# Hymba layer: LRU and retention branches, gated FFN, final RMSNorm

A Trainium2 kernel in Tile, and a series of changes to it. Each change is traced through the code, then its result is given.

The kernel runs a list `program` of steps; before each step weight halves are loaded up to three ahead, and `tick` after each step calls what `defer` has put off. Weights and activations are split into a high and a low float32r part, and TensorE sums three products of them in PSUM, in four `pmm` and four `paux` banks. An FFN or down `block` works on quads of 256 rows by 1024 columns: most take eight products into c11, c12, c21 and c22, and summed quads take seven, four of them into p1, p5, p6 and p7. VectorE and ScalarE evacuate the banks, and they and GpSimd gate, normalise and scan, with most intermediate tiles sharing the tag `act`. Order comes from the recorded tile accesses, and each tag's slots are given out in the order in which the code first writes its tiles.

## The inputs

The reference program's inputs, by name, type and shape:

~~~text
x: float32 [1, 256, 2048]
ln1_w: float32 [1, 2048]
w_in: float32 [1, 2048, 6144]
conv_w: float32 [1, 4, 1024]
conv_b: float32 [1, 1024]
gate_a_w: float32 [1, 8, 128, 128]
gate_a_b: float32 [1, 1024]
gate_x_w: float32 [1, 8, 128, 128]
gate_x_b: float32 [1, 1024]
lru_lambda: float32 [1, 1024]
ret_gn_w: float32 [1, 1024]
w_out: float32 [1, 2048, 2048]
ln2_w: float32 [1, 2048]
w_ffn_gate: float32 [1, 2048, 5632]
w_ffn_up: float32 [1, 2048, 5632]
w_ffn_down: float32 [1, 5632, 2048]
final_norm_w: float32 [2048]
~~~

## The kernel

This version passes the check below.

~~~python
import math
from contextlib import ExitStack
import concourse.bass as bass
import concourse.tile as tile
from concourse import mybir
from concourse._compat import with_exitstack
F32 = mybir.dt.float32
F32R = mybir.dt.float32r
AF = mybir.ActivationFunctionType
ALU = mybir.AluOpType
PSUM = bass.MemoryType.PSUM
P = 128
D = 2048
S = 256
KT = D // P
DFF = 5632
FT = DFF // P
NLRU = 8
NH = 8
EPS = 1e-6
TINY = 1e-30
C_LN1, C_LN2, C_CW, C_CB, C_BA, C_BX, C_LAM, C_GN = 0, 16, 32, 64, 72, 80, 88, 96
N_SMALL = 104
SUMMED = (2, 4)
SUMMED_DOWN = (2, 6, 10, 14, 18)
@with_exitstack
def tile_hymba_layer(ctx: ExitStack, tc: tile.TileContext, A: dict, out: bass.AP):
    nc = tc.nc
    v, act, pool, pe = nc.vector, nc.scalar, nc.gpsimd, nc.tensor
    cpool = ctx.enter_context(tc.tile_pool(name="consts", bufs=1))
    apool = ctx.enter_context(tc.tile_pool(name="acts", bufs=58))
    xpool = ctx.enter_context(tc.tile_pool(name="resid", bufs=10))
    rpool = ctx.enter_context(tc.tile_pool(name="raw", bufs=5))
    wpool = ctx.enter_context(tc.tile_pool(name="split", bufs=4))
    early = ctx.enter_context(ExitStack())
    epool = early.enter_context(tc.tile_pool(name="conv", bufs=2))
    tpool = early.enter_context(tc.tile_pool(name="tmp", bufs=8))
    late = []
    pmm = ctx.enter_context(tc.tile_pool(name="pmm", bufs=4, space=PSUM))
    paux = ctx.enter_context(tc.tile_pool(name="paux", bufs=4, space=PSUM))
    counter = [0]
    def nm(s):
        counter[0] += 1
        return f"{s}_{counter[0]}"
    def act_tile(name, dt=F32):
        return apool.tile([P, 512], dt, tag="act", name=nm(name))
    def late_tile(name, dt=F32):
        return late[0].tile([P, 512], dt, tag="late", name=nm(name))
    def tmp(name):
        return tpool.tile([P, S], F32, tag="tmp", name=nm(name))
    def bank(name):
        return pmm.tile([P, 512], F32, tag="mm", name=nm(name))
    def aux(name):
        return paux.tile([P, 512], F32, tag="aux", name=nm(name))
    xt = []
    for i in range(KT // 2):
        xt.append(xpool.tile([P, 512], F32, tag="xh", name=f"x_{i}"))
    small = cpool.tile([P, N_SMALL], F32, name="small")
    def xs(k):
        return xt[k // 2][:, (k % 2) * S : (k % 2) * S + S]
    ident = cpool.tile([P, P], F32, name="ident")
    ones = cpool.tile([P, P], F32, name="ones")
    eps_t = cpool.tile([P, 1], F32, name="eps_t")
    v.memset(ones, 1.0)
    v.memset(eps_t, EPS)
    warm = cpool.tile([P, 1], F32, name="warm")
    act.activation(out=warm, in_=eps_t, func=AF.Tanh)
    ps_warm = aux("warm")
    for _ in range(9):
        pe.matmul(ps_warm[:, :P], ones, ones, start=True, stop=True)
    def col(c):
        return small[:, c : c + 1]
    def split(dst_h, dst_l, src):
        act.copy(out=dst_h, in_=src)
        v.tensor_tensor(out=dst_l, in0=src, in1=dst_h.bitcast(F32), op=ALU.subtract)
    class Unit:
        def __init__(self, src, pieces=1, before=None, after=None):
            self.src, self.pieces, self.before, self.after = src, pieces, before, after
            self.h, self.l = [], []
        def load(self, j):
            raw = rpool.tile([P, 1024], F32, tag="raw", name=nm("raw"))
            h = wpool.tile([P, 1024], F32R, tag="wh", name=nm("wh"))
            l = wpool.tile([P, 1024], F32R, tag="wl", name=nm("wl"))
            n = 1024 // self.pieces
            for p in range(self.pieces):
                o = p * n
                nc.sync.dma_start(out=raw[:, o : o + n], in_=self.src[:, j * 1024 + o : j * 1024 + o + n])
                if self.before:
                    self.before(j * self.pieces + p)
            for p in range(self.pieces):
                o = p * n
                split(h[:, o : o + n], l[:, o : o + n], raw[:, o : o + n])
                if self.after:
                    self.after(j * self.pieces + p)
            self.h.append(h)
            self.l.append(l)
        def part(self, k, w, c0, cw):
            o = k * w + c0
            j, o = o // 1024, o % 1024
            return self.h[j][:, o : o + cw], self.l[j][:, o : o + cw]
    halfway = []
    program = []
    def mm_fm(ps, wh, wl, hl, first, last):
        pe.matmul(ps, wh, hl, start=first, stop=False)
        pe.matmul(ps[:, :S], wl, hl[:, :S], start=False, stop=last)
    def mm_fm1(ps, wh, wl, hl, first, last):
        pe.matmul(ps, wh, hl[:, :S], start=first, stop=False)
        pe.matmul(ps, wh, hl[:, S:], start=False, stop=False)
        pe.matmul(ps, wl, hl[:, :S], start=False, stop=last)
    def mm_tm(ps, hl, t, wh, wl, first, last):
        if isinstance(hl, tuple):
            h, l, o = hl
            ah, al = h[:, o + t * P : o + t * P + P], l[:, o + t * P : o + t * P + P]
        else:
            ah, al = hl[:, t * P : t * P + P], hl[:, S + t * P : S + t * P + P]
        pe.matmul(ps, ah, wh, start=first, stop=False)
        pe.matmul(ps, ah, wl, start=False, stop=False)
        pe.matmul(ps, al, wh, start=False, stop=last)
    def halves(ps, dst):
        act.copy(out=dst, in_=ps[:, S : 2 * S])
        v.tensor_tensor(out=dst, in0=ps[:, :S], in1=dst, op=ALU.add)
    def fm_tile(unit, acts, order, post, one=False, room=bank):
        def run():
            ps = room("fm")
            for n, k in enumerate(order):
                if n == 8 and halfway:
                    halfway.pop()()
                wh, wl = unit.part(k, P, 0, P)
                if one:
                    mm_fm1(ps[:, :S], wh, wl, acts[k], n == 0, n == len(order) - 1)
                else:
                    mm_fm(ps, wh, wl, acts[k], n == 0, n == len(order) - 1)
            post(ps)
        program.append(([unit], run))
    def tm_block(units, acts, post, together=1, split=()):
        pieces = [(0, 0, 512)] + [(1, c0, cw) for c0, cw in split or [(0, 512)]]
        ps = {}
        def mm(unit, i, k, piece):
            t, c0, cw = piece
            wh, wl = unit.part(k, 512, c0, cw)
            first, last = i == 0 and k == 0, i == len(units) - 1 and k == 3
            mm_tm(ps[piece][:, c0 : c0 + cw], acts(4 * i + k), t, wh, wl, first, last)
        def chunk(first, group):
            def run():
                if first == 0:
                    for piece in pieces:
                        ps[piece] = bank("tm")
                its = [(unit, first + n, k) for n, unit in enumerate(group) for k in range(4)]
                if first + len(group) < len(units):
                    for it in its:
                        for piece in pieces:
                            mm(*it, piece)
                    return
                for piece in pieces:
                    for it in its:
                        mm(*it, piece)
                    t, c0, cw = piece
                    post(t, ps[piece], c0, cw)
            return run
        n = len(units) - together
        for i in range(n):
            program.append(([units[i]], chunk(i, [units[i]])))
        program.append((units[n:], chunk(n, units[n:])))
    later = []
    def defer(steps, f):
        later.append([steps, f])
    def tick():
        due = []
        for e in later:
            e[0] -= 1
        due = [e for e in later if e[0] <= 0]
        for e in due:
            later.remove(e)
        for e in due:
            e[1]()
    def rsqrt_small(dst, var, scale, n):
        t0 = cpool.tile([P, n], F32, name=nm("rs0"))
        t1 = cpool.tile([P, n], F32, name=nm("rs1"))
        act.activation(out=t1, in_=var, func=AF.Sqrt, scale=scale, bias=eps_t)
        v.tensor_scalar(out=t0, in0=var, scalar1=scale, scalar2=EPS, op0=ALU.mult, op1=ALU.add)
        v.reciprocal(out=t1, in_=t1)
        v.tensor_tensor(out=t0, in0=t0, in1=t1, op=ALU.mult)
        v.tensor_tensor(out=t0, in0=t0, in1=t1, op=ALU.mult)
        v.tensor_scalar(out=t0, in0=t0, scalar1=-0.5, scalar2=1.5, op0=ALU.mult, op1=ALU.add)
        v.tensor_tensor(out=dst, in0=t0, in1=t1, op=ALU.mult)
    def rms_scale(sumsq, r_tok, r_bc, then=None):
        ps = aux("rms")
        for t in range(2):
            pe.matmul(ps[:, 2 * t : 2 * t + 2], sumsq[:, t * P : t * P + P], ones[:, 0:2], start=True, stop=True)
        rsqrt_small(r_tok, ps[:, 0:4:2], 1.0 / D, 2)
        dg = tmp("diag")
        for t in range(2):
            v.tensor_scalar(
                out=dg[:, t * P : t * P + P], in0=ident, scalar1=r_tok[:, t : t + 1], scalar2=None, op0=ALU.mult
            )
        def spread():
            ps2 = aux("rmsb")
            pe.matmul(ps2[:, :S], ones, dg, start=True, stop=True)
            act.copy(out=r_bc, in_=ps2[:, :S])
            if then:
                then()
        halfway.append(spread)
    r1_tok = cpool.tile([P, 2], F32, name="r1_tok")
    r1 = cpool.tile([P, S], F32, name="r1")
    r2_tok = cpool.tile([P, 2], F32, name="r2_tok")
    sumsq = cpool.tile([P, 512], F32, name="sumsq")
    u = [None] * KT
    def make_u(k):
        hl = act_tile("u", F32R)
        act.activation(out=hl[:, :S], in_=xs(k), func=AF.Copy, scale=col(C_LN1 + k))
        v.scalar_tensor_tensor(
            out=hl[:, S:], in0=xs(k), scalar=col(C_LN1 + k), in1=hl[:, :S].bitcast(F32),
            op0=ALU.mult, op1=ALU.subtract,
        )
        u[k] = hl
        if k == 1:
            act.activation(out=sumsq, in_=xt[0], func=AF.Square)
        elif k % 2:
            sq = act_tile("sq")
            act.activation(out=sq, in_=xt[k // 2], func=AF.Square)
            pool.tensor_tensor(out=sumsq, in0=sumsq, in1=sq, op=ALU.add)
        if k == KT - 1:
            pool.tensor_tensor(out=sumsq[:, :S], in0=sumsq[:, :S], in1=sumsq[:, S:], op=ALU.add)
    gw = [None] * 4
    c2 = cpool.tile([P, NLRU], F32, name="c2")
    xcs = [None] * NLRU
    xc = [None] * 4
    tt = [None] * 4
    iu = [None] * 4
    hs = [None] * 4
    def pair(lst, n, name):
        if lst[n // 2] is None:
            lst[n // 2] = act_tile(name)
        return lst[n // 2][:, (n % 2) * S : (n % 2) * S + S]
    def load_gates():
        for i in range(4):
            raw = act_tile("gw")
            nc.sync.dma_start(out=raw, in_=A["gates"][i])
            gw[i] = (act_tile("gh", F32R), act_tile("gl", F32R))
            split(gw[i][0], gw[i][1], raw)
    def lru_decay():
        lam = small[:, C_LAM : C_LAM + NLRU]
        n8 = [P, NLRU]
        al, e, q, s, p = (cpool.tile(n8, F32, name=nm("lam")) for _ in range(5))
        v.scalar_tensor_tensor(out=al, in0=lam, scalar=-1.0, in1=lam, op0=ALU.mult, op1=ALU.max)
        act.activation(out=e, in_=al, func=AF.Tanh, scale=1.0 / 16.0)
        v.tensor_scalar(out=q, in0=e, scalar1=1.0, scalar2=None, op0=ALU.add)
        v.reciprocal(out=q, in_=q)
        v.scalar_tensor_tensor(out=e, in0=e, scalar=1.0, in1=q, op0=ALU.subtract, op1=ALU.mult)
        for _ in range(3):
            v.tensor_tensor(out=e, in0=e, in1=e, op=ALU.mult)
        v.tensor_scalar(out=q, in0=e, scalar1=2.0, scalar2=None, op0=ALU.add)
        v.reciprocal(out=q, in_=q)
        v.tensor_tensor(out=q, in0=q, in1=e, op=ALU.mult)
        v.tensor_tensor(out=s, in0=q, in1=q, op=ALU.mult)
        v.tensor_scalar(out=p, in0=s, scalar1=1.0 / 19.0, scalar2=None, op0=ALU.mult)
        for m in range(8, 0, -1):
            v.scalar_tensor_tensor(out=p, in0=p, scalar=1.0 / (2 * m + 1), in1=s, op0=ALU.add, op1=ALU.mult)
        v.scalar_tensor_tensor(out=p, in0=p, scalar=1.0, in1=q, op0=ALU.add, op1=ALU.mult)
        v.tensor_scalar(out=al, in0=lam, scalar1=-1.0, scalar2=0.0, op0=ALU.mult, op1=ALU.max)
        v.scalar_tensor_tensor(out=p, in0=p, scalar=2.0, in1=al, op0=ALU.mult, op1=ALU.add)
        v.tensor_scalar(out=c2, in0=p, scalar1=4.0, scalar2=None, op0=ALU.mult)
    def lru_in(n, ps):
        xe = epool.tile([P, 260], F32, tag="xe", name=nm("xe"))
        pool.memset(xe[:, 0:3], 0.0)
        v.tensor_tensor(out=xe[:, 3 : 3 + S], in0=ps[:, :S], in1=r1, op=ALU.mult)
        c = pair(xc, n, "xc")
        act.activation(out=c, in_=xe[:, 0:S], func=AF.Identity, scale=col(C_CW + n), bias=col(C_CB + n))
        for tap in range(1, 4):
            v.scalar_tensor_tensor(
                out=c, in0=xe[:, tap : tap + S], scalar=col(C_CW + 8 * tap + n), in1=c, op0=ALU.mult, op1=ALU.add
            )
        xcs[n] = act_tile("xcs", F32R)
        split(xcs[n][:, :S], xcs[n][:, S:], c)
    def lru_gate(n):
        c = pair(xc, n, "xc")
        ps = aux("gate")
        for g in range(2):
            wh, wl = (w[:, (n % 2) * 256 + g * P : (n % 2) * 256 + g * P + P] for w in gw[n // 2])
            mm_fm1(ps[:, g * S : g * S + S], wh, wl, xcs[n], True, True)
        r, i = tmp("r"), tmp("i")
        act.activation(out=r, in_=ps[:, :S], func=AF.Sigmoid, bias=col(C_BA + n))
        act.activation(out=i, in_=ps[:, S:], func=AF.Sigmoid, bias=col(C_BX + n))
        t = pair(tt, n, "tt")
        act.activation(out=t, in_=r, func=AF.Tanh, scale=c2[:, n : n + 1])
        v.tensor_scalar(out=t, in0=t, scalar1=TINY, scalar2=None, op0=ALU.max)
        pool.tensor_tensor(out=pair(iu, n, "iu"), in0=i, in1=c, op=ALU.mult)
    root = [None] * 4
    def lru_roots():
        for i in range(4):
            root[i] = act_tile("root")
            act.activation(out=root[i], in_=tt[i], func=AF.Sqrt)
    def lru_scan(n):
        t, s = pair(tt, n, "tt"), pair(root, n, "root")
        p, a, b = tmp("p"), tmp("a"), tmp("b")
        v.scalar_tensor_tensor(out=p, in0=t, scalar=1.0, in1=s, op0=ALU.add, op1=ALU.mult)
        v.reciprocal(out=p, in_=p)
        v.scalar_tensor_tensor(out=a, in0=t, scalar=1.0, in1=s, op0=ALU.subtract, op1=ALU.mult)
        v.scalar_tensor_tensor(out=a, in0=a, scalar=-1.0, in1=p, op0=ALU.mult, op1=ALU.mult)
        act.activation(out=b, in_=s, func=AF.Square)
        v.tensor_tensor(out=b, in0=b, in1=t, op=ALU.add)
        v.tensor_tensor(out=b, in0=b, in1=p, op=ALU.mult)
        v.tensor_tensor(out=b, in0=b, in1=pair(iu, n, "iu"), op=ALU.mult)
        v.tensor_tensor_scan(out=pair(hs, n, "hs"), data0=a, data1=b, initial=0.0, op0=ALU.mult, op1=ALU.add)
    y = [None] * KT
    def lru_out(n, ps):
        g, q = tmp("g"), tmp("q")
        v.tensor_tensor(out=g, in0=ps[:, :S], in1=r1, op=ALU.mult)
        act.activation(out=q, in_=g, func=AF.Square, scale=math.sqrt(0.044715))
        v.scalar_tensor_tensor(out=q, in0=q, scalar=1.0, in1=g, op0=ALU.add, op1=ALU.mult)
        act.activation(out=q, in_=q, func=AF.Tanh, scale=math.sqrt(2.0 / math.pi))
        v.scalar_tensor_tensor(out=g, in0=q, scalar=1.0, in1=g, op0=ALU.add, op1=ALU.mult)
        v.scalar_tensor_tensor(out=g, in0=g, scalar=0.5, in1=pair(hs, n, "hs"), op0=ALU.mult, op1=ALU.mult)
        hl = act_tile("y", F32R)
        split(hl[:, :S], hl[:, S:], g)
        y[n] = hl
    trig = [None]
    cr = cpool.tile([P, S], F32, name="cr")
    sr = cpool.tile([P, S], F32, name="sr")
    decay = [None] * NH
    qk = {}
    vv = [None] * 4
    sg = [None] * 4
    oo = [None] * 4
    def load_ret():
        for h in range(NH):
            decay[h] = act_tile("decay")
            pool.dma_start(out=decay[h][:, :384], in_=A["decay"][h])
    def rope_tables():
        pool.tensor_tensor(out=cr, in0=trig[0][:, :S], in1=r1, op=ALU.mult)
        pool.tensor_tensor(out=sr, in0=trig[0][:, S:], in1=r1, op=ALU.mult)
    half = {}
    def qk_half(which, j, e, ps):
        t = tmp("qk")
        halves(ps, t)
        half[(which, j, e)] = t
        if e == 1:
            a, b = half.pop((which, j, 0)), t
            o = act_tile("rope")
            m, n = tmp("m"), tmp("n")
            pool.tensor_tensor(out=m, in0=b, in1=sr, op=ALU.mult)
            pool.tensor_tensor(out=n, in0=a, in1=sr, op=ALU.mult)
            v.tensor_tensor(out=a, in0=a, in1=cr, op=ALU.mult)
            v.tensor_tensor(out=b, in0=b, in1=cr, op=ALU.mult)
            for g in range(2):
                rows, cs = slice(64 * g, 64 * g + 64), slice(S * g, S * g + S)
                v.tensor_tensor(out=o[0:64, cs], in0=a[rows, :], in1=m[rows, :], op=ALU.subtract)
                v.tensor_tensor(out=o[64:128, cs], in0=b[rows, :], in1=n[rows, :], op=ALU.add)
            qk[(which, j)] = o
    def v_out(c, t, ps):
        vv[2 * t + c] = act_tile("v")
        act.activation(out=vv[2 * t + c], in_=ps, func=AF.Copy, scale=r1_tok[:, t : t + 1])
    def rg_out(c, t, ps):
        g, s = act_tile("rg"), act_tile("sg")
        act.activation(out=g, in_=ps, func=AF.Copy, scale=r1_tok[:, t : t + 1])
        act.activation(out=s, in_=g, func=AF.Tanh, scale=0.5)
        v.scalar_tensor_tensor(out=s, in0=s, scalar=1.0, in1=g, op0=ALU.add, op1=ALU.mult)
        sg[2 * t + c] = s
    def head(h):
        cs = slice(S * (h % 2), S * (h % 2) + S)
        q, k = qk[("q", h // 2)][:, cs], qk[("k", h // 2)][:, cs]
        ps = aux("sc")
        pe.matmul(ps[:, 0:S], k[:, 0:P], q, start=True, stop=True)
        pe.matmul(ps[:, S : S + P], k[:, P:S], q[:, P:S], start=True, stop=True)
        sc = act_tile("sc")
        v.tensor_tensor(out=sc[:, :384], in0=ps[:, :384], in1=decay[h][:, :384], op=ALU.mult)
        def pv():
            c, o = h // 4, (h % 4) * P
            po = aux("pv")
            v0, v1 = vv[c][:, o : o + P], vv[2 + c][:, o : o + P]
            pe.matmul(po[:, 0:P], sc[:, 0:P], v0, start=True, stop=True)
            pe.matmul(po[:, P : 2 * P], sc[:, P : 2 * P], v0, start=True, stop=False)
            pe.matmul(po[:, P : 2 * P], sc[:, 2 * P : 3 * P], v1, start=False, stop=True)
            for t in range(2):
                if oo[2 * t + c] is None:
                    oo[2 * t + c] = act_tile("o")
                act.copy(out=oo[2 * t + c][:, o : o + P], in_=po[:, t * P : t * P + P])
        defer(1, pv)
    mv = cpool.tile([P, 16, 2], F32, name="mv")
    gr = cpool.tile([P, 16], F32, name="gr")
    gnh = cpool.tile([P, NH], F32, name="gnh")
    def group_norm():
        for t in range(2):
            for h in range(NH):
                o = oo[2 * t + h // 4][:, (h % 4) * P : (h % 4) * P + P]
                st = epool.tile([P, 6], F32, tag="st", name=nm("st"))
                v.bn_stats(out=st, in_=o)
                v.bn_aggr(out=mv[:, 8 * t + h, :], in_=st)
        rsqrt_small(gr, mv[:, :, 1], 1.0, 16)
        v.tensor_scalar(out=gnh, in0=small[:, C_GN : C_GN + NH], scalar1=0.5, scalar2=None, op0=ALU.mult)
    def group_norm_apply(i):
        t, c = i % 2, i // 2
        for h in range(4 * c, 4 * c + 4):
            o = oo[2 * t + c][:, (h % 4) * P : (h % 4) * P + P]
            n = 8 * t + h
            pool.tensor_scalar(
                out=o, in0=o, scalar1=mv[:, n, 0:1], scalar2=gr[:, n : n + 1], op0=ALU.subtract, op1=ALU.mult
            )
        o = oo[2 * t + c]
        pool.tensor_tensor(out=o, in0=o, in1=sg[2 * t + c], op=ALU.mult)
    def ret_y(h):
        ps = aux("yt")
        for t in range(2):
            o = oo[2 * t + h // 4][:, (h % 4) * P : (h % 4) * P + P]
            pe.transpose(ps[:, t * P : t * P + P], o, ident)
        hl = act_tile("y", F32R)
        g = gnh[:, h : h + 1]
        act.activation(out=hl[:, :S], in_=ps[:, :S], func=AF.Copy, scale=g)
        v.scalar_tensor_tensor(
            out=hl[:, S:], in0=ps[:, :S], scalar=g, in1=hl[:, :S].bitcast(F32), op0=ALU.mult, op1=ALU.subtract
        )
        y[NLRU + h] = hl
    hh = [None] * (KT // 2)
    hf = [None]
    class Left:
        names = ("a11", "a21", "a12", "a22", "s1", "s2", "s3", "s4")
        def __init__(self, f, sums):
            self.h, self.l = [act_tile("ah", F32R)], [act_tile("al", F32R)]
            split(self.h[0], self.l[0], f)
            if sums:
                a11, a21, a12, a22 = (f[:, n * P : n * P + P] for n in range(4))
                g = act_tile("s")
                s1, s2, s3, s4 = (g[:, n * P : n * P + P] for n in range(4))
                v.tensor_tensor(out=s1, in0=a22, in1=a21, op=ALU.subtract)
                v.tensor_tensor(out=s2, in0=a11, in1=s1, op=ALU.add)
                v.tensor_tensor(out=s3, in0=a11, in1=a21, op=ALU.subtract)
                v.tensor_tensor(out=s4, in0=a12, in1=s2, op=ALU.subtract)
                self.h.append(act_tile("sh", F32R))
                self.l.append(act_tile("sl", F32R))
                split(self.h[1], self.l[1], g)
        def __getitem__(self, which):
            n = self.names.index(which)
            o = n % 4 * P
            return self.h[n // 4][:, o : o + P], self.l[n // 4][:, o : o + P]
    def out_post(f, ps):
        x = xs(f)
        if f < KT - 2:
            t = act_tile("op")[:, :S]
            halves(ps, t)
            v.tensor_tensor(out=x, in0=x, in1=t, op=ALU.add)
        else:
            v.tensor_tensor(out=x, in0=ps[:, :S], in1=x, op=ALU.add)
        if f % 2 == 0:
            hf[0] = act_tile("hf")
        act.activation(out=hf[0][:, (f % 2) * S : (f % 2) * S + S], in_=x, func=AF.Copy, scale=col(C_LN2 + f))
        if f % 2:
            hh[f // 2] = Left(hf[0], f // 2 in SUMMED)
        sq = sumsq[:, :S] if f == 0 else act_tile("sq")[:, :S]
        act.activation(out=sq, in_=x, func=AF.Square)
        if f:
            v.tensor_tensor(out=sumsq[:, :S], in0=sumsq[:, :S], in1=sq, op=ALU.add)
    r2_half = cpool.tile([P, 2], F32, name="r2_half")
    r2_sq = cpool.tile([P, 2], F32, name="r2_sq")
    def norm2():
        ps = bank("rms")
        for t in range(2):
            pe.matmul(ps[:, 2 * t : 2 * t + 2], sumsq[:, t * P : t * P + P], ones[:, 0:2], start=True, stop=True)
        rsqrt_small(r2_tok, ps[:, 0:4:2], 1.0 / D, 2)
        v.tensor_scalar(out=r2_half, in0=r2_tok, scalar1=0.5, scalar2=None, op0=ALU.mult)
        v.tensor_tensor(out=r2_sq, in0=r2_half, in1=r2_tok, op=ALU.mult)
    htok = {}
    def resid_tok(cb):
        for t in range(2):
            ps = bank("ht")
            for i in range(4):
                pe.transpose(ps[:, i * P : i * P + P], xs(4 * cb + i)[:, t * P : t * P + P], ident)
            htok[(cb, t)] = xpool.tile([P, 512], F32, tag="xh", name=nm("htok"))
            act.copy(out=htok[(cb, t)], in_=ps)
    NB = DFF // 512
    ff = [None] * (FT // 2)
    class Quad:
        def __init__(self, src, sums, before=None):
            self.src, self.sums, self.before = src, sums, before
            self.parts = {}
        def cut(self, names, raw):
            h, l = (wpool.tile([P, 1024], F32R, tag=g, name=nm(g)) for g in ("wh", "wl"))
            split(h, l, raw)
            for n, name in enumerate(names):
                self.parts[name] = h[:, n * 512 : n * 512 + 512], l[:, n * 512 : n * 512 + 512]
        def load(self, half):
            r = rpool.tile([P, 1024], F32, tag="raw", name=nm("raw"))
            nc.sync.dma_start(out=r, in_=self.src[:, half * 1024 : half * 1024 + 1024])
            if half == 0 and self.before:
                self.before()
            if not self.sums:
                self.cut(("b22", "b21") if half else ("b11", "b12"), r)
                return
            if half == 0:
                self.ra = r
                self.parts["b11"] = act_tile("bh", F32R), act_tile("bl", F32R)
                split(*self.parts["b11"], r[:, :512])
                return
            b11, b12, b22, b21 = self.ra[:, :512], self.ra[:, 512:], r[:, :512], r[:, 512:]
            ta, tb = (rpool.tile([P, 1024], F32, tag="raw", name=nm("sum")) for _ in range(2))
            t1, t2, t3, t4 = ta[:, :512], ta[:, 512:], tb[:, :512], tb[:, 512:]
            v.tensor_tensor(out=t1, in0=b11, in1=b12, op=ALU.add)
            v.tensor_tensor(out=t2, in0=t1, in1=b22, op=ALU.add)
            self.cut(("t1", "t2"), ta)
            v.tensor_tensor(out=t3, in0=b12, in1=b22, op=ALU.add)
            v.tensor_tensor(out=t4, in0=t2, in1=b21, op=ALU.add)
            self.cut(("t3", "t4"), tb)
            self.cut(("b22", "b21"), r)
    EIGHT = (
        ("c11", "a11", "b11"), ("c11", "a12", "b21"), ("c21", "a21", "b11"), ("c21", "a22", "b21"),
        ("c12", "a11", "b12"), ("c12", "a12", "b22"), ("c22", "a21", "b12"), ("c22", "a22", "b22"),
    )
    SEVEN = (
        ("p1", "a11", "b11"), ("p5", "s1", "t1"), ("p6", "s2", "t2"), ("p7", "s3", "t3"),
        ("c11", "a12", "b21"), ("c21", "a22", "t4"), ("c12", "s4", "b22"),
    )
    def block(quads, lefts, post, ps, tail=(), after=None):
        n = len(quads) - (2 if tail else 0)
        todo = [(i, c, a, b, 0, 512) for i, q in enumerate(quads[:n]) for c, a, b in (SEVEN if q.sums else EIGHT)]
        for c, c0, cw in tail:
            todo += [(n, c, a, b, c0, cw, i) for i in range(n, len(quads)) for o, a, b in EIGHT if o == c[:3]]
        firsts, lasts = {}, {}
        for m, (_, c, *_) in enumerate(todo):
            firsts.setdefault(c, m)
            lasts[c] = m
        at = [0]
        def step(i):
            def run():
                while at[0] < len(todo) and todo[at[0]][0] == i:
                    m, (_, c, a, b, c0, cw, *q) = at[0], todo[at[0]]
                    if firsts[c] == m:
                        ps[c] = (aux if c in ("c11", "c12", "c21", "c22") else bank)(c)
                    q = q[0] if q else i
                    (ah, al), (bh, bl) = lefts[q][a], (t[:, c0 : c0 + cw] for t in quads[q].parts[b])
                    p, last = ps[c][:, c0 : c0 + cw], lasts[c] == m
                    pe.matmul(p, ah, bh, start=firsts[c] == m, stop=False)
                    pe.matmul(p, ah, bl, start=False, stop=False)
                    pe.matmul(p, al, bh, start=False, stop=last)
                    if last:
                        post(c)
                    at[0] += 1
                if after:
                    after(i)
            return run
        for i in range(n):
            program.append(([quads[i]], step(i)))
        if tail:
            program.append((quads[n:], step(n)))
    def ffn_block(j):
        def after(i):
            if j == 0 and i == SUMMED[-1] + 1:
                norm2()
            if j in (1, 2) and i < 2:
                resid_tok(2 * j - 2 + i)
            if j == NB - 1 and i == 0:
                load_fw()
        ps = {}
        quads = [Quad(A["w_gu"][j * (KT // 2) + i], i in SUMMED) for i in range(KT // 2)]
        block(quads, hh, ffn_post(j, ps), ps, after=after)
    def ffn_post(j, ps):
        part = {}
        def other(c, name, a, b, op=ALU.subtract):
            part[c] = act_tile(name)
            v.tensor_tensor(out=part[c], in0=a, in1=b, op=op)
        def gated(t):
            g, u, th = part["c21" if t else "c11"], part["c22" if t else "c12"], act_tile("th")
            act.activation(out=th, in_=g, func=AF.Tanh, scale=r2_half[:, t : t + 1])
            v.scalar_tensor_tensor(out=g, in0=th, scalar=1.0, in1=g, op0=ALU.add, op1=ALU.mult)
            v.scalar_tensor_tensor(out=g, in0=u, scalar=r2_sq[:, t : t + 1], in1=g, op0=ALU.mult, op1=ALU.mult)
        def turn(b):
            pt = bank("ft")
            for c in range(2):
                for t, g in enumerate((part["c11"], part["c21"])):
                    o = c * S + t * P
                    pe.transpose(pt[:, o : o + P], g[:, (2 * b + c) * P : (2 * b + c) * P + P], ident)
            ff[2 * j + b] = act_tile("ff")
            act.copy(out=ff[2 * j + b], in_=pt)
        def post(c):
            if c == "p1":
                part["c11"] = act_tile("c11")
                act.copy(out=part["c11"], in_=ps[c])
            elif c == "p7":
                n = act_tile("n")
                v.tensor_tensor(out=n, in0=ps["p6"], in1=part["c11"], op=ALU.subtract)
                other("c12", "c12", n, ps["p5"])
                other("c21", "c21", n, ps["p7"])
                other("c22", "c22", part["c21"], ps["p5"])
            elif c in ("c11", "c12", "c22"):
                v.tensor_tensor(out=part[c], in0=ps[c], in1=part[c], op=ALU.add)
            elif c == "c21":
                v.tensor_tensor(out=part[c], in0=ps[c], in1=part[c], op=ALU.subtract)
            if c == "c12":
                gated(0)
            if c == "c22":
                gated(1)
                defer(2, lambda: turn(0))
                defer(3, lambda: turn(1))
        return post
    fw = [None] * 4
    def load_fw():
        for c in range(4):
            fw[c] = late_tile("fw")
            nc.sync.dma_start(out=fw[c], in_=A["final_norm_w"][c * 512 : c * 512 + 512].partition_broadcast(P))
    ssq = cpool.tile([P, 2, 5], F32, name="ssq")
    pre = cpool.tile([P, 2], F32, name="pre")
    m3 = cpool.tile([P, 2], F32, name="m3")
    r3 = cpool.tile([P, 2], F32, name="r3")
    dl = [None] * (FT // 2)
    def down_block(d):
        ps = {}
        def make(p):
            dl[p] = Left(ff[p], p in SUMMED_DOWN)
        def tile_of(c):
            return 2 * d + int(c[2]) - 1, int(c[1]) - 1
        def into(c, a, b=None, op=ALU.add):
            h = htok[tile_of(c)]
            t = a
            if b is not None:
                t = act_tile("part")
                v.tensor_tensor(out=t, in0=a, in1=b, op=ALU.subtract)
            v.tensor_tensor(out=h, in0=h, in1=t, op=op)
            return t
        def post(c):
            if c == "p1":
                ps["a1"] = act_tile("part")
                act.copy(out=ps["a1"], in_=ps[c])
                into("c11", ps["a1"])
            elif c == "p7":
                n = act_tile("n")
                v.tensor_tensor(out=n, in0=ps["p6"], in1=ps["a1"], op=ALU.subtract)
                into("c12", n, ps["p5"])
                m = into("c21", n, ps["p7"], ALU.subtract)
                into("c22", m, ps["p5"])
            elif c[0] == "c":
                cb, t = tile_of(c)
                if d and c == "c22":
                    h = htok[cb, t]
                    v.tensor_tensor(out=h[:, :S], in0=ps[c][:, :S], in1=h[:, :S], op=ALU.add)
                    down_post(cb, t, 0, S)
                    v.tensor_tensor(out=h[:, S:], in0=ps[c][:, S:], in1=h[:, S:], op=ALU.add)
                elif c == "c22b":
                    h = htok[cb, t][:, S:]
                    v.tensor_tensor(out=h, in0=ps[c][:, S:], in1=h, op=ALU.add)
                    down_post(cb, t, S, S)
                else:
                    h = htok[cb, t]
                    v.tensor_tensor(out=h, in0=ps[c], in1=h, op=ALU.add)
                    down_post(cb, t, 0, 512)
        n = FT // 2
        quads = [
            Quad(A["w_down"][d * n + i], i in SUMMED_DOWN, (lambda i=i: make(i)) if d == 0 else None) for i in range(n)
        ]
        tail = [("c11", 0, 512), ("c12", 0, 512), ("c21", 0, 512)]
        tail += [("c22", 0, S), ("c22b", S, S)] if d else [("c22", 0, 512)]
        block(quads, dl, post, ps, tail)
    def down_post(cb, t, c0, cw):
        h = htok[(cb, t)][:, c0 : c0 + cw]
        n = cb + (c0 > 0)
        j = act_tile("junk")
        act.activation(out=j[:, :cw], in_=h, func=AF.Square, accum_out=ssq[:, t, n : n + 1])
        if c0 + cw < 512 or cb < 3:
            pool.tensor_tensor(out=h, in0=h, in1=fw[cb][:, c0 : c0 + cw], op=ALU.mult)
            if (cb, t) == (2, 0):
                act.activation(out=warm, in_=ssq[:, t, n : n + 1], func=AF.Sqrt)
            if n == 2 + t:
                p = pre[:, t : t + 1]
                v.tensor_reduce(out=p, in_=ssq[:, t, : n + 1], axis=mybir.AxisListType.X, op=ALU.add)
                v.tensor_scalar(out=p, in0=p, scalar1=1.0 / D, scalar2=EPS, op0=ALU.mult, op1=ALU.add)
            return
        q, r, w = ssq[:, t, n : n + 1], r3[:, t : t + 1], m3[:, t : t + 1]
        act.activation(out=r, in_=q, func=AF.Sqrt, scale=1.0 / D, bias=pre[:, t : t + 1])
        v.tensor_scalar(out=w, in0=q, scalar1=1.0 / D, scalar2=pre[:, t : t + 1], op0=ALU.mult, op1=ALU.add)
        v.reciprocal(out=r, in_=r)
        v.tensor_scalar(out=w, in0=w, scalar1=-0.5, scalar2=r, op0=ALU.mult, op1=ALU.mult)
        v.tensor_scalar(out=w, in0=w, scalar1=r, scalar2=1.5, op0=ALU.mult, op1=ALU.add)
        v.tensor_scalar(out=r, in0=w, scalar1=r, scalar2=None, op0=ALU.mult)
        rows = out[t * P : t * P + P, :]
        for c in (0, 1, 3, 2):
            z = htok[(c, t)]
            if c == 3:
                v.scalar_tensor_tensor(
                    out=h, in0=h, scalar=r, in1=fw[cb][:, c0 : c0 + cw], op0=ALU.mult, op1=ALU.mult
                )
                if c0:
                    v.tensor_scalar(out=z[:, :c0], in0=z[:, :c0], scalar1=r, scalar2=None, op0=ALU.mult)
            elif c == 2 and t == 0:
                pool.tensor_scalar(out=z, in0=z, scalar1=r, scalar2=None, op0=ALU.mult)
            elif c == 1:
                act.activation(out=z, in_=z, func=AF.Copy, scale=r)
            else:
                v.tensor_scalar(out=z, in0=z, scalar1=r, scalar2=None, op0=ALU.mult)
            (act if c % 2 and t else nc.sync).dma_start(out=rows[:, c * 512 : c * 512 + 512], in_=z)
    def load_x(k):
        if k == 0:
            nc.sync.dma_start(out=small, in_=A["small"])
        if k < 2:
            nc.sync.dma_start(out=xt[0][:, k * S : k * S + S], in_=A["x"][0][:, k * S : k * S + S])
        elif k % 2 == 0:
            nc.sync.dma_start(out=xt[k // 2], in_=A["x"][k // 2])
    g0 = [
        Unit(A["w_lx0"][i], 2, lambda k, i=i: load_x(4 * i + k), lambda k, i=i: make_u(4 * i + k)) for i in range(4)
    ]
    g0_ps = []
    def group0(i):
        def run():
            if i == 0:
                for _ in range(4):
                    g0_ps.append(bank("g0"))
            for k in range(4):
                a = u[4 * i + k]
                for p in range(3):
                    for f in range(4):
                        wh, wl = g0[i].part(k, 512, f * P, P)
                        pe.matmul(
                            g0_ps[f][:, :S], (wh, wh, wl)[p], a[:, S:] if p == 1 else a[:, :S],
                            start=i == 0 and k == 0 and p == 0, stop=i == 3 and k == 3 and p == 2,
                        )
                if i == 3 and k == 2:
                    rms_scale(sumsq[:, :S], r1_tok, r1, then)
            if i == 1:
                nc.sync.dma_start(out=ident, in_=A["ident"])
            if i == 3:
                load_gates()
                trig[0] = act_tile("trig")
                nc.sync.dma_start(out=trig[0], in_=A["trig"])
        def then():
            for n in range(4):
                lru_in(n, g0_ps[n])
                defer(5 + n, lambda n=n: lru_gate(n))
            lru_decay()
        return run
    for i in range(4):
        program.append(([g0[i]], group0(i)))
    for n in range(4, NLRU):
        def post(ps, n=n):
            defer(1, lambda: lru_in(n, ps))
            defer(9, lambda: lru_gate(n))
            if n == NLRU - 1:
                defer(10, lru_roots)
                for m in range(NLRU):
                    defer((12, 15, 18, 20, 22, 24, 26, 28)[m], lambda m=m: lru_scan(m))
        fm_tile(Unit(A["w_lx1"][n - 4]), u, range(KT), post, one=True, room=aux if n < 6 else bank)
    first = [True]
    for which in ("k", "q"):
        for j in range(4):
            for e in range(2):
                def post(ps, which=which, j=j, e=e):
                    if first[0]:
                        rope_tables()
                        first[0] = False
                    if (which, j, e) == ("q", 1, 0):
                        load_ret()
                    qk_half(which, j, e, ps)
                fm_tile(Unit(A["w_" + which][2 * j + e]), u, range(KT), post)
    for c in range(2):
        tm_block([Unit(A["w_v"][4 * c + i]) for i in range(4)], lambda k: u[k], lambda t, ps, c0, cw, c=c: v_out(c, t, ps))
    for c in range(2):
        def post(t, ps, c0, cw, c=c):
            rg_out(c, t, ps)
            if t == 1 and c == 1:
                defer(2, group_norm)
                for i in range(4):
                    defer(2, lambda i=i: group_norm_apply(i))
                for h in range(NH):
                    defer(7 + h // 4, lambda h=h: ret_y(h))
        tm_block([Unit(A["w_rg"][4 * c + i]) for i in range(4)], lambda k: u[k], post)
    head_at = len(program) - 8
    for n in range(NLRU):
        fm_tile(Unit(A["w_lg"][n]), u, range(KT), lambda ps, n=n: lru_out(n, ps), one=True)
    order = list(range(6)) + list(range(NLRU, KT)) + [6, 7]
    for f in range(KT):
        fm_tile(Unit(A["w_out"][f]), y, order, lambda ps, f=f: out_post(f, ps), one=f >= KT - 2)
    def swap():
        early.close()
        late.append(ctx.enter_context(tc.tile_pool(name="late", bufs=5)))
    program.append(([], swap))
    for j in range(NB):
        ffn_block(j)
    for d in range(2):
        down_block(d)
    AHEAD = 3
    loads = [(un, j) for units, _ in program for un in units for j in range(2)]
    done, need = 0, 0
    for step, (units, run) in enumerate(program):
        need += 2 * len(units)
        while done < min(len(loads), need + AHEAD):
            un, j = loads[done]
            un.load(j)
            done += 1
        if head_at <= step < head_at + NH:
            head(step - head_at)
        run()
        tick()
    while later:
        tick()
def _fm(w, np):
    k, n = w.shape
    return w.reshape(k // P, P, n // P, P).transpose(2, 1, 0, 3).reshape(n // P, P, k)
def _tm(w, np):
    k, n = w.shape
    a = w.reshape(k // 512, 4, P, n // 512, 512).transpose(3, 0, 2, 1, 4)
    return a.reshape(n // 512 * (k // 512), P, 2048)
def _sides(w):
    k, n = w.shape
    a = w.reshape(k, n // 1024, 2, 512)
    return (a[:, :, e].reshape(k, n // 2) for e in range(2))
def _quads(left, right, np):
    k, n = left.shape
    a, b = (w.reshape(k // 256, 2, P, n // 512, 512).transpose(3, 0, 1, 2, 4) for w in (left, right))
    q = np.stack([a[:, :, 0], b[:, :, 0], b[:, :, 1], a[:, :, 1]], axis=3)
    return q.reshape(n // 512 * (k // 256), P, 2048)
def _rope_order(np):
    idx = []
    for j in range(NH // 2):
        for e in range(2):
            for h in (2 * j, 2 * j + 1):
                idx.extend(range(h * P + 64 * e, h * P + 64 * e + 64))
    return np.array(idx)
def kernel(**inputs):
    import numpy as np
    import concourse.bacc as bacc
    from concourse.bass_utils import run_bass_kernel_spmd
    f32 = np.float32
    g = {k: np.asarray(a) for k, a in inputs.items()}
    w_in = g["w_in"][0]
    seg = [w_in[:, i * 1024 : i * 1024 + 1024] for i in range(6)]
    rope = _rope_order(np)
    def cols(a):
        return a.reshape(-1, P).T
    arrays = {
        "x": g["x"][0].T.reshape(KT // 2, 2, P, S).transpose(0, 2, 1, 3).reshape(KT // 2, P, 512),
        "small": np.concatenate(
            [
                cols(g["ln1_w"][0]), cols(g["ln2_w"][0]), cols(g["conv_w"][0].reshape(-1)), cols(g["conv_b"][0]),
                cols(g["gate_a_b"][0]), cols(g["gate_x_b"][0]), cols(g["lru_lambda"][0]), cols(g["ret_gn_w"][0]),
            ],
            axis=1,
        ),
        "gates": np.stack([g["gate_a_w"][0], g["gate_x_w"][0]], axis=1)
        .reshape(4, 2, 2, P, P).transpose(0, 3, 1, 2, 4).reshape(4, P, 512),
        "w_lx0": _tm(seg[0][:, :512], np),
        "w_lx1": _fm(seg[0][:, 512:], np),
        "w_lg": _fm(seg[1], np),
        "w_q": _fm(seg[2][:, rope], np),
        "w_k": _fm(seg[3][:, rope], np),
        "w_v": _tm(seg[4], np),
        "w_rg": _tm(seg[5], np),
        "w_out": _fm(g["w_out"][0], np),
        "w_gu": _quads(g["w_ffn_gate"][0], g["w_ffn_up"][0], np),
        "w_down": _quads(*_sides(g["w_ffn_down"][0]), np),
        "final_norm_w": g["final_norm_w"],
    }
    pos = np.arange(S, dtype=f32)
    inv = (f32(10000.0) ** (-np.arange(0, P, 2, dtype=f32) / f32(P))).astype(f32)
    ang = (pos[:, None] * inv[None, :]).astype(f32)
    trig = np.concatenate([np.cos(ang).T, np.sin(ang).T], axis=1).astype(f32)
    arrays["trig"] = np.concatenate([trig, trig], axis=0)
    lg = np.log1p(-np.exp2(-5.0 - np.arange(NH, dtype=np.float64)))
    i, j = np.arange(S)[None, :], np.arange(P)[:, None]
    dec = np.where(i >= j, np.exp(lg[:, None, None] * np.maximum(i - j, 0)), 0.0) * P**-0.5
    arrays["decay"] = np.concatenate([dec, dec[:, :, :P]], axis=2).astype(f32)
    arrays["ident"] = np.eye(P, dtype=f32)
    nc = bacc.Bacc("TRN2", target_bir_lowering=False, num_devices=1)
    feed, aps = {}, {}
    for name, a in arrays.items():
        a = np.ascontiguousarray(a)
        feed[f"in_{name}"] = a
        aps[name] = nc.dram_tensor(f"in_{name}", a.shape, mybir.dt.from_np(a.dtype), kind="ExternalInput").ap()
    out = nc.dram_tensor("out", (S, D), F32, kind="ExternalOutput").ap()
    with tile.TileContext(nc, schedule_with_timeline_sim=True) as tc:
        tile_hymba_layer(tc, aps, out)
    r = run_bass_kernel_spmd(nc, [feed], core_ids=[0])
    return r.results[0]["out"].reshape(1, S, D)
~~~

## The check

Each version is built for the chip and then run in the instruction-level simulator with its race detector on. The run must end, and the outputs must be finite and agree with the reference within bounds. A version can fail by a data race (a PSUM bank conflict among them), a semaphore race, a deadlock, NaN or inf, wrong values, a read of memory that it has not written, or a refusal by the build. The simulator fills memory that was never written with NaN and refuses most reads of bytes that still belong to an earlier tile. Tile gives a tile its slot at its first write; tiles of one tag take their slots in the order in which the code first writes them, while other ready work may be reordered; a deadlock over slots is found when the kernel is built.

## Change 1, to the kernel above

~~~diff
--- before.py
+++ after.py
@@ -794,10 +794,6 @@
     k, n = w.shape
     a = w.reshape(k // 512, 4, P, n // 512, 512).transpose(3, 0, 2, 1, 4)
     return a.reshape(n // 512 * (k // 512), P, 2048)
-def _sides(w):
-    k, n = w.shape
-    a = w.reshape(k, n // 1024, 2, 512)
-    return (a[:, :, e].reshape(k, n // 2) for e in range(2))
 def _quads(left, right, np):
     k, n = left.shape
     a, b = (w.reshape(k // 256, 2, P, n // 512, 512).transpose(3, 0, 1, 2, 4) for w in (left, right))
@@ -841,7 +837,7 @@
         "w_rg": _tm(seg[5], np),
         "w_out": _fm(g["w_out"][0], np),
         "w_gu": _quads(g["w_ffn_gate"][0], g["w_ffn_up"][0], np),
-        "w_down": _quads(*_sides(g["w_ffn_down"][0]), np),
+        "w_down": _tm(g["w_ffn_down"][0], np),
         "final_norm_w": g["final_norm_w"],
     }
     pos = np.arange(S, dtype=f32)
~~~

The host now packs `w_down` with `_tm` instead of `_quads(*_sides(...))`, and `_sides` is removed. Two things are to be checked: whether `A["w_down"]` keeps a shape that the index `d * n + i` and the two 1024-column loads of `Quad.load` fit, and whether each block holds b11, b12, b22, b21 in that order, for the rows of `dl[i]` and the columns `tile_of` names.

`w_down` is 5632 by 2048. `_tm` reshapes it to (11, 4, 128, 4, 512) and, after the transpose, to (44, 128, 2048). With `n = FT // 2` = 22, `d * n + i` runs from 0 to 43, and `Quad.load` reads columns 0 to 1023 and 1024 to 2047. Every load is in range, so nothing is refused and nothing unwritten is read.

`ff[i]` is turned from feature tiles 2i and 2i+1, so `dl[i]` stands for rows 256i to 256i+255. `tile_of` sends c11 and c21 to column block 2d, c12 and c22 to 2d+1. A `_tm` block holds four row tiles of one column block: block `d * n + i` starts at row 512·(i mod 11) and lies in column block 2d for i below 11, else in 2d+1.

In block 0 the place of b12 holds rows 128 to 255 of columns 0 to 511, where rows 0 to 127 of columns 512 to 1023 belong; b22 and b21 hold rows 256 to 511. Block 1 starts at row 512, while `dl[1]` starts at 256, so even b11 is foreign. Finite but wrong sums are added to `htok`.

Verdict: it gives wrong values.

Result: the version gave wrong values.

~~~text
output 0 (1, 256, 2048): relative error 1.093e+00 (under 2e-2 is asked for); farthest at (0, 188, 749): 28.23381996154785 for -18.903562545776367
~~~

## Change 2, to the kernel above

~~~diff
--- before.py
+++ after.py
@@ -21,8 +21,8 @@
 TINY = 1e-30
 C_LN1, C_LN2, C_CW, C_CB, C_BA, C_BX, C_LAM, C_GN = 0, 16, 32, 64, 72, 80, 88, 96
 N_SMALL = 104
-SUMMED = (2, 4)
-SUMMED_DOWN = (2, 6, 10, 14, 18)
+SUMMED = 2
+SUMMED_DOWN = 5
 @with_exitstack
 def tile_hymba_layer(ctx: ExitStack, tc: tile.TileContext, A: dict, out: bass.AP):
     nc = tc.nc
@@ -444,7 +444,7 @@
             hf[0] = act_tile("hf")
         act.activation(out=hf[0][:, (f % 2) * S : (f % 2) * S + S], in_=x, func=AF.Copy, scale=col(C_LN2 + f))
         if f % 2:
-            hh[f // 2] = Left(hf[0], f // 2 in SUMMED)
+            hh[f // 2] = Left(hf[0], f // 2 < SUMMED)
         sq = sumsq[:, :S] if f == 0 else act_tile("sq")[:, :S]
         act.activation(out=sq, in_=x, func=AF.Square)
         if f:
@@ -542,14 +542,14 @@
             program.append((quads[n:], step(n)))
     def ffn_block(j):
         def after(i):
-            if j == 0 and i == SUMMED[-1] + 1:
+            if j == 0 and i == SUMMED:
                 norm2()
-            if j in (1, 2) and i < 2:
-                resid_tok(2 * j - 2 + i)
+            if j == 0 and i > 3:
+                resid_tok(i - 4)
             if j == NB - 1 and i == 0:
                 load_fw()
         ps = {}
-        quads = [Quad(A["w_gu"][j * (KT // 2) + i], i in SUMMED) for i in range(KT // 2)]
+        quads = [Quad(A["w_gu"][j * (KT // 2) + i], i < SUMMED) for i in range(KT // 2)]
         block(quads, hh, ffn_post(j, ps), ps, after=after)
     def ffn_post(j, ps):
         part = {}
@@ -587,8 +587,9 @@
                 gated(0)
             if c == "c22":
                 gated(1)
-                defer(2, lambda: turn(0))
-                defer(3, lambda: turn(1))
+                wait = SUMMED_DOWN if j == NB - 1 else SUMMED
+                defer(wait + 1, lambda: turn(0))
+                defer(wait + 2, lambda: turn(1))
         return post
     fw = [None] * 4
     def load_fw():
@@ -603,7 +604,7 @@
     def down_block(d):
         ps = {}
         def make(p):
-            dl[p] = Left(ff[p], p in SUMMED_DOWN)
+            dl[p] = Left(ff[p], p < SUMMED_DOWN)
         def tile_of(c):
             return 2 * d + int(c[2]) - 1, int(c[1]) - 1
         def into(c, a, b=None, op=ALU.add):
@@ -642,7 +643,7 @@
                     down_post(cb, t, 0, 512)
         n = FT // 2
         quads = [
-            Quad(A["w_down"][d * n + i], i in SUMMED_DOWN, (lambda i=i: make(i)) if d == 0 else None) for i in range(n)
+            Quad(A["w_down"][d * n + i], i < SUMMED_DOWN, (lambda i=i: make(i)) if d == 0 else None) for i in range(n)
         ]
         tail = [("c11", 0, 512), ("c12", 0, 512), ("c21", 0, 512)]
         tail += [("c22", 0, S), ("c22b", S, S)] if d else [("c22", 0, 512)]
~~~

The summed quads become the first 2 of each FFN block and the first 5 of each down block, `resid_tok` moves into FFN block 0, and `turn` is deferred by `wait`. Two things are to be checked: whether `pmm` has a bank for each `norm2`, `resid_tok` and `turn` beside p1, p5, p6, p7, and whether 58 `act` slots serve `dl`, the prefetched b11 tiles and `junk`.

Step 0 of an FFN block opens p1, p5, p6 and p7, all four `pmm` banks. Quad 1 is the last summed one, so the posts of p1 and p7 in step 1 read them for the last time. In block 0 `norm2` follows step 2 and `resid_tok(i - 4)` follows steps 4 to 7. `defer(wait + 1, ...)` is set in step 7 and counts down there, in step 0 and in step 1 of the next block, so `turn(0)` follows those posts. For the last block `wait` is 5: `turn(0)` follows down step 4, where quad 4's p7 is posted. `ff[20]` is first read by the load before step 18.

`dl` comes to 22·2 + 5·2 = 54 `act` tiles. Before the first down block's tail, quads 0 and 1 of the second add two b11 tiles each: 58. `junk` must wait. Only p1 reads b11, and quad 0's p1 products need `dl[0]` and a free `pmm` bank, nothing from `junk`. They return two slots, each `junk` is released after its `Square`, and quad 2's pair then also fits.

Verdict: it passes the check.

Result: the version passed the check.

## Change 3, on top of change 2

~~~diff
--- before.py
+++ after.py
@@ -22,20 +22,20 @@
 C_LN1, C_LN2, C_CW, C_CB, C_BA, C_BX, C_LAM, C_GN = 0, 16, 32, 64, 72, 80, 88, 96
 N_SMALL = 104
 SUMMED = 2
-SUMMED_DOWN = 5
+SUMMED_DOWN = 0
 @with_exitstack
 def tile_hymba_layer(ctx: ExitStack, tc: tile.TileContext, A: dict, out: bass.AP):
     nc = tc.nc
     v, act, pool, pe = nc.vector, nc.scalar, nc.gpsimd, nc.tensor
     cpool = ctx.enter_context(tc.tile_pool(name="consts", bufs=1))
-    apool = ctx.enter_context(tc.tile_pool(name="acts", bufs=58))
+    apool = ctx.enter_context(tc.tile_pool(name="acts", bufs=53))
     xpool = ctx.enter_context(tc.tile_pool(name="resid", bufs=10))
-    rpool = ctx.enter_context(tc.tile_pool(name="raw", bufs=5))
-    wpool = ctx.enter_context(tc.tile_pool(name="split", bufs=4))
+    rpool = ctx.enter_context(tc.tile_pool(name="raw", bufs=7))
+    wpool = ctx.enter_context(tc.tile_pool(name="split", bufs=3))
     early = ctx.enter_context(ExitStack())
     epool = early.enter_context(tc.tile_pool(name="conv", bufs=2))
     tpool = early.enter_context(tc.tile_pool(name="tmp", bufs=8))
-    late = []
+    late = [ctx.enter_context(tc.tile_pool(name="late", bufs=5))]
     pmm = ctx.enter_context(tc.tile_pool(name="pmm", bufs=4, space=PSUM))
     paux = ctx.enter_context(tc.tile_pool(name="paux", bufs=4, space=PSUM))
     counter = [0]
@@ -546,8 +546,6 @@
                 norm2()
             if j == 0 and i > 3:
                 resid_tok(i - 4)
-            if j == NB - 1 and i == 0:
-                load_fw()
         ps = {}
         quads = [Quad(A["w_gu"][j * (KT // 2) + i], i < SUMMED) for i in range(KT // 2)]
         block(quads, hh, ffn_post(j, ps), ps, after=after)
@@ -766,11 +764,12 @@
     for f in range(KT):
         fm_tile(Unit(A["w_out"][f]), y, order, lambda ps, f=f: out_post(f, ps), one=f >= KT - 2)
     def swap():
-        early.close()
-        late.append(ctx.enter_context(tc.tile_pool(name="late", bufs=5)))
+        pass
     program.append(([], swap))
     for j in range(NB):
         ffn_block(j)
+        if j == 0:
+            program.append(([], load_fw))
     for d in range(2):
         down_block(d)
     AHEAD = 3
~~~

Down-projection sums are switched off, `acts`, `raw` and `split` are resized, `late` is opened at the start, and `load_fw` becomes a program step after FFN block 0. Two things are to be checked: whether the tail's two quads can get their `wh` and `wl` tiles from three slots, and whether `turn`, with that step's added `tick`, can get its `pmm` bank and `act` slot beside p1, p5, p6, p7.

Without sums each half of a quad is one `cut`, so the tail's quads 20 and 21 ask for four `wh` and four `wl` tiles against three slots. For every c tile quad 20's products come before quad 21's, and they read only quad 20's two cuts. They can run for all c tiles while quad 21's second half waits, and then return two slots. No circle stands there.

`turn(0)` of FFN block 0 is deferred by `wait + 1` = 3. One tick falls in step 7, one in the `load_fw` step and one in step 0 of block 1. So `turn(0)` is coded after step 0, where p1, p5, p6 and p7 hold all four `pmm` banks; their posts come in step 1.

The `ft` bank needs p1's release, by `act.copy(out=part["c11"], in_=ps[c])`, or that of p5 to p7, by p7's post, which begins with `n`. Both first write `act` tiles coded after `ff[0]`, so they wait for `ff[0]`. `ff[0]` is copied from `ft`. The circle is closed whatever `act` slots are free, and the build finds a deadlock.

Verdict: it deadlocks.

Result: the version deadlocked.

~~~text
DeadlockException: Deadlock detected!
Tile ft_909_4821 (needed by I-4822, InstMatmult from kernel.py::567) is waiting for a slot of tag 'mm' of pool 'pmm' (bufs=4); all of that tag's slots are held by p1_902_4793, p5_903_4797, p6_904_4801, p7_905_4805.
Tile wh_972_5127 (needed by I-5129, InstTensorCopy from kernel.py::74) is waiting for a slot of tag 'wh' of pool 'split' (bufs=3); all of that tag's slots are held by wh_958_5065, wh_960_5071, wh_962_5075.
Tile c11_985_5163 (needed by I-5164, InstMatmult from kernel.py::530) is waiting for a slot of tag 'aux' of pool 'paux' (bufs=4); all of that tag's slots are held by c11_906_4809, c12_908_4817, c21_907_4813, c22_930_4908.
[cut]
~~~

## Change 4, to the kernel above

~~~diff
--- before.py
+++ after.py
@@ -593,7 +593,7 @@
     fw = [None] * 4
     def load_fw():
         for c in range(4):
-            fw[c] = late_tile("fw")
+            fw[c] = act_tile("fw")
             nc.sync.dma_start(out=fw[c], in_=A["final_norm_w"][c * 512 : c * 512 + 512].partition_broadcast(P))
     ssq = cpool.tile([P, 2, 5], F32, name="ssq")
     pre = cpool.tile([P, 2], F32, name="pre")
~~~

The four `fw` tiles are taken from the `act` tag instead of the `late` pool. Two things are to be checked: whether the last `ffn_block` has `act` slots for `fw` beside `hh`, `ff` and the `part` tiles, and whether 58 slots cover `fw`, all of `dl` and the `ff` tile being split when `make` builds the last `Left` tiles.

`load_fw` runs in step 0 of the last `ffn_block`. There `hh` holds 8·2 + 2·2 = 20 `act` tiles, `ff` 18, block 9's c11 and c21 two, quad 2's b11 two and `fw` four: 46 of 58. `hh[i]` falls away after step i, so this block's `part` tiles have room.

In the first `down_block` quad 18 is the last summed one, so p1 and p7 are posted in step 18. The loads have by then called `make` up to 20: `dl[0]` to `dl[20]` hold 21·2 + 5·2 = 52, and `fw` makes 56. `ff[21]` is the 57th, since `make(21)` comes before step 19. The post of p1 takes `ps["a1"]`, the 58th. The post of p7 asks for `n`, a 59th.

`ps["a1"]` is released only after `n` is computed from it. `make(21)` would free `ff[21]`, but its `ah` follows `n` in the tag's order. Without `dl[21]` the c tiles never finish, so `down_post` never reads `fw`, and their four `aux` banks stay held. The second block's c11 cannot open, so `dl` is never released. The circle is closed.

Verdict: it deadlocks.

Result: the version deadlocked.

~~~text
DeadlockException: Deadlock detected!
Tile n_1888_9179 (needed by I-9180, InstTensorTensor from kernel.py::624) is waiting for a slot of tag 'act' of pool 'acts' (bufs=58); all of that tag's slots are held by ah_1664_8219, ah_1672_8259, ah_1682_8311, ah_1705_8385, ah_1715_8432, ah_1727_8473, ah_1735_8513, ah_1752_8576, ah_1760_8616, ah_1768_8653, ah_1776_8693, ah_1793_8756, ah_1801_8796, ah_1809_8833, ah_1817_8873, ah_1834_8936, ah_1842_8976, ah_1850_9013, ah_1858_9053, ah_1875_9116, ah_1883_9156, al_1665_8220, al_1673_8260, al_1683_8312, al_1706_8386, al_1716_8433, al_1728_8474, al_1736_8514, al_1753_8577, al_1761_8617, al_1769_8 [cut]
[cut]
~~~

## Change 5, on top of change 2

~~~diff
--- before.py
+++ after.py
@@ -546,8 +546,6 @@
                 norm2()
             if j == 0 and i > 3:
                 resid_tok(i - 4)
-            if j == NB - 1 and i == 0:
-                load_fw()
         ps = {}
         quads = [Quad(A["w_gu"][j * (KT // 2) + i], i < SUMMED) for i in range(KT // 2)]
         block(quads, hh, ffn_post(j, ps), ps, after=after)
@@ -771,6 +769,8 @@
     program.append(([], swap))
     for j in range(NB):
         ffn_block(j)
+        if j == 0:
+            program.append(([], load_fw))
     for d in range(2):
         down_block(d)
     AHEAD = 3
~~~

`load_fw` moves from the first step of the last FFN block to a program step of its own after FFN block 0. Two things are to be checked: whether `late[0]` is open and its slots stay held by `fw` until `down_post` reads them, and whether block 0's deferred `turn` calls, counted with the added `tick`, can get their `pmm` bank and `act` slot beside p1, p5, p6, p7 of block 1.

`swap` is a step before block 0 and appends the pool to `late`, so `late[0]` exists when the `load_fw` step runs. The four `fw` tiles take four of its five slots, nothing else calls `late_tile`, and they stay allocated until `down_post` has read them. This place holds.

The added step has its own `tick`. In step 7 of block 0 the post of c22 calls `defer(wait + 1, ...)` with `wait` = 2. The three ticks fall in step 7, in the `load_fw` step and in step 0 of block 1, so `turn(0)` is coded between steps 0 and 1. Step 0 has given all four `pmm` banks to p1, p5, p6 and p7, and step 1 holds their posts.

`ft` therefore waits for a bank. p1's bank is released by the copy into `part["c11"]`, the others by p7's post, which first writes `n`. These are `act` tiles coded after `ff[0]`, and one tag is first written in code order. At most 26 of 58 `act` slots are held, but `ff[0]` must come first, and it is copied from `ft`. `ft` waits for itself: a deadlock.

Verdict: it deadlocks.

Result: the version deadlocked.

~~~text
DeadlockException: Deadlock detected!
Tile ft_909_4823 (needed by I-4824, InstMatmult from kernel.py::567) is waiting for a slot of tag 'mm' of pool 'pmm' (bufs=4); all of that tag's slots are held by p1_902_4795, p5_903_4799, p6_904_4803, p7_905_4807.
Tile c11_985_5165 (needed by I-5166, InstMatmult from kernel.py::530) is waiting for a slot of tag 'aux' of pool 'paux' (bufs=4); all of that tag's slots are held by c11_906_4811, c12_908_4819, c21_907_4815, c22_930_4910.
Tile wh_974_5135 (needed by I-5137, InstTensorCopy from kernel.py::74) is waiting for a slot of tag 'wh' of pool 'split' (bufs=4); all of that tag's slots are held by wh_958_5067, wh_960_5073, wh_962_5077, wh_972_5129.
[cut]
~~~

## Change 6, on top of change 2

~~~diff
--- before.py
+++ after.py
@@ -22,7 +22,7 @@
 C_LN1, C_LN2, C_CW, C_CB, C_BA, C_BX, C_LAM, C_GN = 0, 16, 32, 64, 72, 80, 88, 96
 N_SMALL = 104
 SUMMED = 2
-SUMMED_DOWN = 5
+SUMMED_DOWN = 2
 @with_exitstack
 def tile_hymba_layer(ctx: ExitStack, tc: tile.TileContext, A: dict, out: bass.AP):
     nc = tc.nc
~~~

`SUMMED_DOWN` drops from 5 to 2, so only the first two quads of each down block use the seven-product form, and the last FFN block's `turn` calls are deferred less. Two things are to be checked: whether those `turn` calls come after the post of p7 has read the `pmm` banks, and whether `act` slots suffice for `dl`, the prefetched b11 tiles, the remaining `ff` and the `part` tiles.

For the last FFN block `wait` is now 2, so `turn(0)` is deferred by 3 in step 7. The ticks fall in step 7, down step 0 and down step 1. p1, p5, p6 and p7 take the four `pmm` banks in down step 0, and quad 1 is the last with `q.sums`, so p1's copy and p7's post lie in the run of step 1, before its tick. `ft` follows four read banks, and `turn(1)` follows step 2. `make(20)`, the first reader of `ff[20]`, comes before step 18.

At p7's post in down step 1, `make` has reached 3: `dl` holds 4·2 + 2·2 = 12 `act` tiles, `ff[4]` to `ff[19]` 16, block 10's c11 and c21 two, and `ps["a1"]`, `n` and three `part` tiles five: at most 35, as quad 1's b11 was last read before p1's copy. At `make(21)` it is 46 + 1 + 2 = 49. In the tail the full `dl` has 22·2 + 2·2 = 48, the second block's two prefetched b11 pairs four and the four `junk` tiles four: at most 56. All stay below 58, so each tile finds a slot in code order.

Verdict: it passes the check.

Result: the version passed the check.
